# A change to a kernel

A Trainium2 kernel in raw Bass. Each change is traced through the code before it is run; then its result is given, and at the end why.

## The inputs

From the reference program:

~~~python
D_MODEL = 1024
BATCH = 1
SEQ = 256
DEPTH = 1
DEC_BATCH = 1
DEC_SEQ = 1024
PAST_LEN = 256
GRID_W = 64
N_DIR = 2
HG_WIDTH = 512
HG_HEADS = 4
HG_DK = 128
HG_DV = HG_WIDTH // HG_HEADS
HG_CHUNK = 16
LRU_WIDTH = 512
LRU_BLOCKS = 8
LRU_BLOCK = LRU_WIDTH // LRU_BLOCKS
LRU_C = 8.0
CONV_W = 4
CONV_LEFT = 2
D_FF = 4 * D_MODEL
EPS = 1e-6
POS_BASE = 10000.0
HG_QF = N_DIR * HG_HEADS * HG_DK
SPLITS = (HG_QF, 2 * HG_QF, 2 * HG_QF + HG_WIDTH, 2 * HG_QF + 2 * HG_WIDTH,
          2 * HG_QF + 2 * HG_WIDTH + LRU_WIDTH)
IN_COLS = 2 * HG_QF + 2 * HG_WIDTH + 2 * LRU_WIDTH
MIX_WIDTH = HG_WIDTH + LRU_WIDTH
kernel_name = "hybrid_hgrn2_rglru_diffusion_step"
_drawn_inputs = setup_inputs
def setup_inputs(seed: int = 0) -> dict:
    key = jax.random.key(seed)
    ks = jax.random.split(key, 26)
    def nrm(k, shape, s):
        return jax.random.normal(k, shape, jnp.float32) * s
    a8 = jax.random.uniform(ks[20], (DEPTH, N_DIR, LRU_WIDTH), jnp.float32, minval=0.9, maxval=0.999)
    a = a8 ** (1.0 / LRU_C)
    lam = jnp.log(a) - jnp.log1p(-a)
    return {
        'x_prompt': nrm(ks[0], (BATCH, SEQ, D_MODEL), 1.0),
        'x_sample': nrm(ks[1], (DEC_BATCH, DEC_SEQ, D_MODEL), 1.0),
        'c': nrm(ks[2], (DEC_BATCH, D_MODEL), 1.0),
        'state_hgrn': nrm(ks[3], (DEC_BATCH, DEPTH, N_DIR, HG_HEADS, HG_DK, HG_DV), 0.3),
        'state_rglru': nrm(ks[4], (DEC_BATCH, DEPTH, N_DIR, LRU_WIDTH), 0.5),
        'c_ctx': nrm(ks[5], (D_MODEL,), 1.0),
        'w_ada': nrm(ks[6], (DEPTH, D_MODEL, 6 * D_MODEL), 0.5 * D_MODEL ** -0.5),
        'b_ada': nrm(ks[7], (DEPTH, 6 * D_MODEL), 0.02),
        'norm1_gain': 1.0 + nrm(ks[8], (DEPTH, D_MODEL), 0.02),
        'norm2_gain': 1.0 + nrm(ks[9], (DEPTH, D_MODEL), 0.02),
        'w_in': nrm(ks[10], (DEPTH, D_MODEL, IN_COLS), D_MODEL ** -0.5),
        'hg_lb_logits': nrm(ks[11], (DEPTH + 1, N_DIR, HG_HEADS, HG_DK), 0.5),
        'hg_norm_gain': 1.0 + nrm(ks[12], (DEPTH, HG_HEADS, HG_DV), 0.02),
        'conv_w': nrm(ks[13], (DEPTH, CONV_W, LRU_WIDTH), CONV_W ** -0.5),
        'conv_b': nrm(ks[14], (DEPTH, LRU_WIDTH), 0.02),
        'lru_wa': nrm(ks[15], (DEPTH, N_DIR, LRU_BLOCKS, LRU_BLOCK, LRU_BLOCK), LRU_BLOCK ** -0.5),
        'lru_ba': nrm(ks[16], (DEPTH, N_DIR, LRU_WIDTH), 0.02),
        'lru_wx': nrm(ks[17], (DEPTH, N_DIR, LRU_BLOCKS, LRU_BLOCK, LRU_BLOCK), LRU_BLOCK ** -0.5),
        'lru_bx': nrm(ks[18], (DEPTH, N_DIR, LRU_WIDTH), 0.02),
        'lru_lambda': lam,
        'w_out': nrm(ks[21], (DEPTH, MIX_WIDTH, D_MODEL), MIX_WIDTH ** -0.5),
        'w_ff1': nrm(ks[22], (DEPTH, D_MODEL, D_FF), D_MODEL ** -0.5),
        'w_ff2': nrm(ks[23], (DEPTH, D_FF, D_MODEL), D_FF ** -0.5),
        'final_gain': 1.0 + nrm(ks[24], (D_MODEL,), 0.02),
    }
def setup_inputs(seed=0):
    import zlib
    import numpy as np
    out = dict(_drawn_inputs(seed))
    spreads = {}
    factors = {'state_hgrn': 64.0,
     'state_rglru': 3.594,
     'norm1_gain': 3.32,
     'norm2_gain': 18.345,
     'hg_norm_gain': 23.437,
     'lru_ba': 21.96,
     'lru_bx': 8.0,
     'final_gain': 24.529}
    for name, (base, spread) in spreads.items():
        noise = np.random.default_rng([zlib.crc32(name.encode()), seed]).standard_normal(out[name].shape)
        drawn = base * np.exp(spread * noise) if base else spread * noise
        out[name] = __import__('jax').numpy.asarray(drawn.astype(out[name].dtype))
    for name, factor in factors.items():
        out[name] = (out[name] * factor).astype(out[name].dtype)
    return out
~~~

## The kernel

This version passes the check below. Parts that the changes do not touch are left out, as marked.

~~~python
import concourse.bass as bass
from concourse import mybir
from contextlib import ExitStack
F32 = mybir.dt.float32
F32R = mybir.dt.float32r
I32 = mybir.dt.int32
ALU = mybir.AluOpType
ACT = mybir.ActivationFunctionType
P = 128
D_MODEL = 1024
CTX, LAT = 256, 1024
TOKENS = CTX + LAT
GRID_W = 64
KT = D_MODEL // P
IN_BLOCKS, FF_BLOCKS, ADA_BLOCKS = 32, 32, 48
HEADS, DIRS = 4, 2
CHUNKS = TOKENS // P
CTX_CHUNKS = CTX // P
# ... lines 19 to 31 left out
    VEC[_name] = _at
    _at += _n
# ... lines 34 to 40 stand in the diff
AREA = BASE + 3328
class Ctx:
    pass
def ds(at, n=1):
    return bass.ds(at, n)
def peeled(eng, n, body):
    body(0)
    with eng.Fori(1, n) as i:
        body(i)
def first(i):
    return isinstance(i, int) and i == 0
def is_last(h):
    return isinstance(h, int) and h == HEADS - 1
def wait_apart(g, eng, sem, value):
    eng.wait_ge(sem, value)
    eng.wait_ge(g.constants_ready, 1)
# ... lines 57 to 63 left out
        last = nc.tensor.matmul(bank[32 * j:32 * j + 2, 0:n], g.cond_s[:, k, :], tile[:, j * n:(j + 1) * n],
                                start=(k == 0), stop=(k == KT - 1))
# ... lines 66 to 76 left out
def modulation_and_input(nc, g, a):
    ctx = ExitStack()
    with ctx:
        sem = lambda n: ctx.enter_context(nc.semaphore(n))
# ... lines 81 to 90 left out
        x_in = [sem(f"x_in{c}") for c in range(CHUNKS)]
        turned, moved, squared, halved, added, summed = (
            sem(n) for n in ("turned", "moved", "squared", "halved", "added", "summed"))
        rooted, rstd_ready, spread, rstd_all_ready = (
            sem(n) for n in ("rooted", "rstd_ready", "spread", "rstd_all_ready"))
# ... lines 96 to 99 left out
        EARLY_CHUNKS = 6
# ... lines 101 to 160 left out
        def _(pe):
# ... lines 162 to 169 left out
            def sums(c):
                pe.wait_ge(added, c + 1)
                part = int(c >= EARLY_CHUNKS)
# ... lines 173 to 217 left out
        def _(dve):
# ... lines 219 to 222 left out
            def move(c):
# ... lines 224 to 231 left out
                for r in range(2):
                    row = 2 * (c - CTX_CHUNKS) + r
# ... lines 234 to 370 left out
def split_weights(nc, act, dve, i, s, ring):
    if act is not None:
# ... lines 373 to 375 left out
        nc.scalar.activation(ring.hi[:, s, :], ring.raw[:, s, :], ACT.Copy).then_inc(ring.hi_ready[s], 1)
# ... lines 377 to 380 left out
class Ring:
    def __init__(self, nc, name, kb, sem=None, raw_slots=2):
        if sem is not None:
            two = lambda n: [sem(f"{name}{n}{s}") for s in range(2)]
# ... lines 385 to 392 left out
(S_SELF, S_LEVELS, S_HALF32, S_HALF64, S_KEYS, S_ADD, S_ADD2, S_OUT, S_OUT2, S_SUM, S_SPREAD) = (
    0, 1, 6, 7, 8, 9, 10, 11, 12, 13, 14)
# ... lines 395 to 405 left out
LATE_BANKS = (2, 4, 5, 6, 7)
STATE_ORDER = ((0, 0), (1, 0), (0, 1), (1, 2), (0, 2), (1, 1))
class Banks:
# ... lines 409 to 418 stand in the diff
        uses += [("lru", d, ax, b) for d in range(DIRS) for ax in range(2) for b in range(3)]
        self.where, self.count = {}, dict.fromkeys(MIX_BANKS, 0)
        for i, name in enumerate(uses):
# ... lines 422 to 426 left out
    def bank(self, name):
        return self.where[name][0]
    def wait_free(self, eng, h, name):
        b, n = self.where[name]
        eng.wait_ge(self.free[b], h * self.count[b] + n + 1)
    def wait_full(self, eng, h, name):
        b, n = self.where[name]
        eng.wait_ge(self.full[b], h * self.count[b] + n + 1)
    def wait_read(self, eng, h, name):
        b, n = self.where[name]
        eng.wait_ge(self.free[b], h * self.count[b] + n + 2)
    def filled(self, ins, name):
        ins.then_inc(self.full[self.bank(name)], 1)
    def read(self, ins, name):
        ins.then_inc(self.free[self.bank(name)], 1)
# ... lines 442 to 462 left out
class FeedForward:
    SHIFT = slice(CTX, CTX + 2)
    HALF = LAT // 2
# ... lines 466 to 475 left out
    TURN_BANKS = ((1, 2), (5, 6))
# ... lines 477 to 480 left out
    def __init__(self, nc, g, a, sem):
        self.nc, self.g, self.a = nc, g, a
        kb = lambda n: n + 0.125
        both = lambda n, shape, lo, hi: (at(nc, n + "_raw", shape, F32, lo), at(nc, n + "_lo", shape, F32R, lo),
# ... lines 485 to 489 left out
        half = [P, KT // 2, self.HALF]
# ... lines 491 to 516 left out
        self.inverted, self.spread, self.rstd_ready, self.xa = own(
            "inverted", "spread", "rstd_ready", "xa")
# ... lines 519 to 536 left out
        self.read, self.scaled, self.relu, self.made, self.stored = (
            four(n) for n in ("read", "scaled", "relu", "made", "stored"))
# ... lines 539 to 557 left out
    def bank(self, i):
        return self.g.bank[self.BANK_OF[i]]
# ... lines 560 to 786 left out
    def vector_pair(self, dve, p, q, last=False):
# ... lines 788 to 828 left out
    def scalar_pair(self, act, p, q, last=False):
# ... lines 830 to 857 left out
    def sync_pair(self, sp, p, q, last=False):
# ... lines 859 to 944 left out
    def place(self, u, last=False):
# ... lines 946 to 954 left out
    def y_banks(self, i):
        pairs = self.TURN_BANKS if i < 8 else ((3, 4), (7, 0))
# ... lines 957 to 959 left out
        last = self.PAIRS - 1
# ... lines 961 to 1049 left out
    def tensor(self, pe, late_added):
# ... lines 1051 to 1057 left out
        def group(n, tiles, following, last=False, between=lambda u: None):
            for u in range(self.UNITS):
# ... lines 1060 to 1064 left out
                for i, (f, slot, turn) in enumerate(tiles):
# ... lines 1066 to 1068 left out
                    ins = exact_product(nc, self.unit_bank(u)[:, 0:tn], self.down[slot][2][:, cols], self.down[slot][1][:, cols],
# ... lines 1070 to 1085 left out
        def turns(u):
            for i in range(CHUNKS):
                if self.turn_after(i) == u:
                    turn(i)
# ... lines 1090 to 1092 left out
    def vector(self, dve):
# ... lines 1094 to 1141 left out
        def add(n, u, last=False):
# ... lines 1143 to 1165 left out
        def scale(i):
# ... lines 1167 to 1171 left out
            for half in range(2):
                part = slice(half * D_MODEL // 2, (half + 1) * D_MODEL // 2)
                nc.vector.scalar_tensor_tensor(self.y[:, order[i], part], self.y_banks(i)[half][:, :], self.y_rstd[:, i:i + 1],
                                               self.gain[:, part], ALU.mult, ALU.mult).then_inc(self.y_scaled, 1)
# ... lines 1176 to 1189 left out
def small_constants(nc, dve, g, small, done, from_act):
    count = [0]
    def link(ins):
        count[0] += 1
        ins.then_inc(done, 1)
# ... lines 1195 to 1219 left out
def projections_and_mixers(nc, g, a):
    ctx = ExitStack()
    with ctx:
        ctx.enter_context(nc.cleanup_on_exit())
        sem = lambda n: nc.alloc_semaphore("mx_" + n)
        two = lambda n: [sem(f"{n}{s}") for s in range(2)]
        buf = lambda n, shape, kb, dt=F32: at(nc, "mx_" + n, shape, dt, kb + 0.125)
        row = [P, TOKENS]
        norm = FirstNorm(nc, g, sem)
        ring, spilled = g.in_ring, sem("spilled")
        raw_in, lo_ready, used = ring.raw_in, ring.lo_ready, ring.used
# ... lines 1231 to 1239 stand in the diff
        v_tok = buf("v_tok", [P, CHUNKS, P], at_row(8))
        k_tok = [buf("k_tok0", [P, CHUNKS, P], at_row(9)), buf("k_tok1", [P, CHUNKS, P], at_row(10))]
        state = [buf("state0", [P, CHUNKS, P], at_row(11)), buf("state1", [P, CHUNKS, P], at_row(12))]
        lx, lg = buf("lx", row, at_row(13)), buf("lg", row, at_row(14))
        o_sq, o_gain = buf("o_sq", row, at_row(1)), buf("o_gain", row, at_row(3))
        xc = buf("xc", row, at_row(4))
        r = [buf("r0", row, at_row(5)), buf("r1", row, at_row(9))]
        ig = [buf("ig0", row, at_row(8)), buf("ig1", row, at_row(10))]
        dec, sq = buf("dec", row, at_row(11)), buf("sq", row, at_row(12))
        tiles = {T_LX: lx, T_LG: lg, T_V: v, T_GATE: gate, T_Q0: q[0], T_F0: f[0], T_Q1: q[1], T_F1: f[1]}
        diag = buf("diag", [P, CHUNKS, 32], 197)
# ... lines 1251 to 1255 left out
        masks = buf("masks", [P, MASKS, 32], 201.5)
        small = buf("small", [P, 16, 8], 203)
        bias, bias_ready = buf("bias", [P, 2, 2], 203.5), sem("bias_ready")
# ... lines 1259 to 1269 left out
        late_lo = [buf("late_lo0", row, at_row(7), F32R), buf("late_lo1", row, at_row(14), F32R)]
        tile_hi = buf("tile_hi", row, at_row(8), F32R)
        lb, one_lb, neg_lb = (small[:, i, :] for i in range(3))
        ada_in, conditioned, rows_ready, rows_turned, mod_done = (
            two("ada_in"), sem("conditioned"), sem("rows_ready"), sem("rows_turned"), sem("mod_done"))
        amp_ready = sem("amp_ready")
        stored = two("stored")
        unit_full, staged = two("unit_full"), two("staged")
        bk = Banks(sem)
        tile_in = {t: sem(f"tile_in{t}") for t in SPILLED}
        const_in, states_in, lru_w_in = sem("const_in"), sem("states_in"), sem("lru_w_in")
# ... lines 1281 to 1286 stand in the diff
            sem("head_done"), sem("head_stored"), sem("tile_done"), sem("tile_stored"), sem("last_stored"),
            sem("lru_stored"))
        conv, lru_exp, ix_ready, gap_ready, gap_root, u_ready, scanned, lg_ready = (
            sem("conv"), sem("lru_exp"), sem("ix_ready"), sem("gap_ready"), sem("gap_root"), sem("u_ready"),
            sem("scanned"), sem("lg_ready"))
        early_in = [sem(f"early_in{b}") for b in range(3)]
        x_in = two("x_in")
        out_in = [sem(f"out_in{i}") for i in range(3)]
        out_hi_ready, out_lo_ready = sem("out_hi_ready"), sem("out_lo_ready")
        early_full, early_added, late_full, late_added = (
# ... lines 1297 to 1315 stand in the diff
                    if u >= SLOTS - LEAD:
                        with_step(h, u, last, h, u + LEAD - SLOTS)
                    elif first(h):
                        project(h, u, last)
                    else:
                        with_step(h, u, last, h - 1, u + LEAD)
            for h in range(HEADS):
# ... lines 1323 to 1330 stand in the diff
        def _(sp):
            def load_tile(h, t):
# ... lines 1333 to 1346 left out
            def load_x(m):
                sp.dma_start(g.x[:, m, :], g.x_scratch[:, m * TOKENS:(m + 1) * TOKENS]).then_inc(x_in[m % 2], 16)
# ... lines 1349 to 1370 left out
            def project(h, u, last):
                load_tiles(h, u)
                if last and u == 22:
                    for s in range(2):
                        sp.wait_ge(lo_ready[s], IN_BLOCKS // 2)
                    load_x(0)
                    sp.wait_ge(conditioned, IN_BLOCKS - 1)
                    sp.dma_start(out_raw[0][:, :], a["w_out"][0, :, :]).then_inc(out_in[0], 16)
                    sp.wait_ge(head_stored, (HEADS - 1) * 32)
                    sp.wait_ge(tile_stored, (HEADS - 1) * 32)
                if last and u in (22, 23):
                    sp.wait_ge(unit_full[u - 22], IN_BLOCKS)
                    load_early(u - 22)
                j = u // 3
                if u % 3 == 0 and not (first(h) and j == 0):
                    if j + 1 < PER_HEAD:
                        load_modulation(h, j + 1)
                    elif not last:
                        load_modulation(h + 1, 0)
                if u % 3 == 1:
                    if first(h) and j == 0:
                        pass
                    elif j + 2 < PER_HEAD:
                        load_weights(h, j + 2)
                    elif not last:
                        load_weights(h + 1, j + 2 - PER_HEAD)
            def mix(h, step):
                if step == 5:
# ... lines 1399 to 1407 left out
                    for ax, w in enumerate(("lru_wa", "lru_wx")):
                        for half in range(2):
                            part = slice(64 * half, 64 * half + 64)
# ... lines 1411 to 1470 left out
        def _(act):
# ... lines 1472 to 1483 left out
            def project(h, u, last):
# ... lines 1485 to 1508 left out
                if b == 0:
                    nc.scalar.activation(bias[:, s, :], g.bank[unit_bank(h, u)][:, CTX:CTX + 2], ACT.Copy).then_inc(bias_ready, 1)
# ... lines 1511 to 1524 left out
                if u == 14:
                    if first(h):
                        act.wait_ge(small_dve, SMALL_STEPS)
                    for d in range(DIRS):
                        act.wait_ge(tile_in[(T_F0, T_F1)[d]], h * 16 + 16)
                        nc.scalar.activation(f[d][:, :], f[d][:, :], ACT.Sigmoid).then_inc(sig_ready, 1)
                if last and u == 22:
                    act.wait_ge(stored[0], HEADS * 32)
                    out_weights(0)
                if u == 18:
                    act.wait_ge(tile_in[T_GATE], h * 16 + 16)
                    nc.scalar.activation(gate[:, :], gate[:, :], ACT.Silu).then_inc(gate_ready, 1)
# ... lines 1537 to 1548 stand in the diff
                        rows, cols = slice(32 * j, 32 * j + 32), slice(32 * (j ^ 1), 32 * (j ^ 1) + 32)
                        ins = nc.scalar.activation(
                            scores[rows, :, cols], g.bank[bk.bank(("half32",))][rows, 0:CHUNKS * 32].rearrange(
                                "p (c t) -> p c t", t=32), ACT.Copy)
                    bk.read(ins, ("half32",))
                if step == S_HALF64:
                    for part in range(2):
                        bk.wait_full(act, h, ("half64", part))
                        for j in range(2):
                            rows, cols = slice(64 * j, 64 * j + 64), slice(64 * (1 - j), 64 * (1 - j) + 64)
                            ins = nc.scalar.activation(
                                scores[rows, 5 * part:5 * part + 5, cols],
# ... lines 1561 to 1567 stand in the diff
                    ins.then_inc(placed, 1)
                if step == S_KEYS:
                    for d, n in STATE_ORDER:
                        c0, kc = GROUPS[n]
                        to_sbuf(h, ("kt", d, n), flat(k_tok[d], c0, kc), kc * P)
# ... lines 1573 to 1594 left out
                if step == S_GATES:
                    act.wait_ge(head_done, h + 1)
                    nc.scalar.activation(late_hi[0][:, :], gate[:, :], ACT.Copy).then_inc(late_hi_ready, 1)
                if step in (S_GATES + 1, S_GATES + 4):
                    d = (step - S_GATES) // 4
                    if d:
                        act.wait_ge(scanned, h * 7 + 2)
# ... lines 1602 to 1620 left out
            def out_weights(m):
                i = out_slot(m)
                act.wait_ge(out_in[i], (m + 1) // 2 * 16 if m else 16)
                nc.scalar.activation(out_hi[i][:, :], out_raw[i][:, :], ACT.Copy).then_inc(out_hi_ready, 1)
            def out(step):
# ... lines 1626 to 1633 left out
                if step == S_LATE_WEIGHTS:
                    act.wait_ge(late_in, 32)
                    nc.scalar.activation(late_w_hi[:, :, :, :], late_raw[:, :, :, :], ACT.Copy
                                         ).then_inc(late_w_hi_ready, 1)
            norm.scalar(act)
            turns(act, project, mix, out)
            for s in range(2):
                act.wait_ge(stored[s], HEADS * 32)
        @block.tensor
# ... lines 1643 to 1649 stand in the diff
                if not (first(h) and u < 6):
                    if b == 0:
                        pe.wait_ge(lo_ready[s], i + 1)
                    if b == 2:
                        pe.wait_ge(staged[s], i * 3 + 1)
                    elif s == 1:
                        pe.wait_ge(staged[0], i * 3 + b + 2)
# ... lines 1657 to 1670 stand in the diff
                    modulation(h, j)
            def modulation(h, j):
# ... lines 1673 to 1676 left out
            def turn_rows(h):
                pe.wait_ge(rows_ready, h * 4 + 4)
                for b in range(2):
# ... lines 1680 to 1706 stand in the diff
                    for n, (c0, kc) in enumerate(GROUPS):
                        transpose(h, ("vt", n), v, c0, kc)
                if step == S_SELF:
                    bk.wait_free(pe, h, ("diag",))
                    pe.wait_ge(q_ready, h * 2 + 2)
                    pe.wait_ge(kf_ready, h * 4 + 4)
                    for c in range(CHUNKS):
                        for j in range(4):
                            for d in range(DIRS):
                                ins = nc.tensor.matmul(
                                    g.bank[bk.bank(("diag",))][32 * j:32 * j + 32, c * 32:(c + 1) * 32],
# ... lines 1718 to 1727 stand in the diff
                            ins = nc.tensor.matmul(g.bank[bk.bank(("half32",))][32 * j:32 * j + 32, c * 32:(c + 1) * 32],
                                                   blocks(k[d], c, 32, j), blocks(q[d], c, 32, j ^ 1),
# ... lines 1730 to 1736 stand in the diff
                        for c in range(5):
                            for d in range(DIRS):
                                ins = nc.tensor.matmul(g.bank[bk.bank(name)][64 * d:64 * d + 64, c * 64:(c + 1) * 64],
                                                       blocks(k[d], 5 * part + c, 64, d),
                                                       blocks(q[d], 5 * part + c, 64, 1 - d), start=True, stop=True)
                        bk.filled(ins, name)
                if step == S_KEYS:
                    pe.wait_ge(qk_ready, h * QK_N + QK_N)
                    for d, n in STATE_ORDER:
                        transpose(h, ("kt", d, n), k[d], *GROUPS[n])
                if step in (S_ADD, S_ADD2):
                    for d, n in (STATE_ORDER[:4], STATE_ORDER[4:])[step - S_ADD]:
                        c0, kc = GROUPS[n]
                        name = ("ds", d, n)
                        bk.wait_read(pe, h, ("kt", d, n))
                        bk.wait_free(pe, h, name)
                        for c in range(kc):
                            ins = nc.tensor.matmul(g.bank[bk.bank(name)][:, c * P:(c + 1) * P], k_tok[d][:, c0 + c, :],
                                                   v_tok[:, c0 + c, :], start=True, stop=True)
                        bk.filled(ins, name)
                if step in (S_OUT, S_OUT2):
                    pe.wait_ge(placed, h + 1)
                    pe.wait_ge(states_in, h * 32 + 32)
                    for n in ((0,), (1, 2))[step - S_OUT]:
# ... lines 1761 to 1764 left out
                        for c in range(kc):
# ... lines 1766 to 1769 left out
                            ins = nc.tensor.matmul(out, state[1][:, c0 + c, :], q[1][:, at_c], start=False, stop=True)
# ... lines 1771 to 1787 left out
            def out(step):
                for u in early_units(step):
# ... lines 1790 to 1800 left out
                    for i, k in enumerate(EARLY):
                        ins = exact_product(nc, g.bank[u % 2][:, 0:n], out_hi[i_out][:, k * P:(k + 1) * P],
                                            out_lo[i_out][:, k * P:(k + 1) * P], early_block(early_hi, b)[:, i, :],
                                            early_block(early_lo, b)[:, i, :], i == 0, i == 5)
                    ins.then_inc(early_full, 1)
                    if u == 0:
# ... lines 1807 to 1813 stand in the diff
                j, b = divmod(u, 3)
                if b == 0 and not (last and j == PER_HEAD - 1) and not (first(h) and j < 2):
                    split_weights(nc, None, dve, h * (PER_HEAD // 2) + (j + 1) // 2, 1 - j % 2, ring)
                if first(h) and u == 0:
                    split_weights(nc, None, dve, 1, 0, ring)
                if first(h) and u == S_SMALL:
                    small_constants(nc, dve, g, small, small_dve, small_act)
                if u == 1 and not first(h):
                    modulation_columns(h - 1)
                if last and u == 23:
                    out_weights(0)
                if u in (15, 18):
                    if not first(h):
                        if u == 15:
                            dve.wait_ge(ix_ready, h * 2)
                        else:
                            dve.wait_ge(tile_done, h)
                    for d in ((0,), (1,))[u // 18]:
                        at_h = ds(h + 4 * d)
                        dve.wait_ge(sig_ready, h * 2 + d + 1)
                        nc.vector.tensor_scalar(k[d][:, :], f[d][:, :], neg_lb[:, at_h], one_lb[:, at_h],
                                                ALU.mult, ALU.add).then_inc(kf_ready, 1)
                        nc.vector.tensor_scalar(f[d][:, :], f[d][:, :], one_lb[:, at_h], lb[:, at_h],
                                                ALU.mult, ALU.add).then_inc(kf_ready, 1)
            def modulation_columns(h):
                dve.wait_ge(rows_turned, h + 1)
                modulation_add(nc, g, g.bank[2], REST, 16 + h * PER_HEAD, 2).then_inc(mod_done, 1)
# ... lines 1841 to 1867 stand in the diff
                    bk.wait_full(dve, h, name)
                    if n:
# ... lines 1870 to 1872 left out
                    for i, (c, into) in enumerate(todo):
# ... lines 1874 to 1876 left out
                        ins = nc.vector.scalar_tensor_tensor(
                            last_state[d][:, :] if into is None else state[d][:, into, :], state[d][:, c, :],
# ... lines 1879 to 1882 left out
                        else:
                            ins.then_inc(state_step, 1)
# ... lines 1885 to 1889 left out
            def convolve(h, taps):
                for tap in taps:
                    if tap == CONV_LEFT:
                        nc.vector.tensor_scalar(xc[:, :], lx[:, :], g.v("conv_w", h + 4 * tap), g.v("conv_b", h),
                                                ALU.mult, ALU.add).then_inc(conv, 1)
# ... lines 1895 to 1902 left out
            def scan(h, d):
                dve.wait_ge(gap_root, h * 2 + d + 1)
                dve.wait_ge(ix_ready, h * 2 + d + 1)
                nc.vector.tensor_tensor(ig[d][:, :], ig[d][:, :], sq[:, :], ALU.mult).then_inc(u_ready, 1)
                dve.wait_ge(u_ready, h * 2 + d + 1)
                for t0, tn, c in SEGS:
                    view = lambda t: t[:, t0:t0 + tn] if d == 0 else t[:, t0:t0 + tn][:, ::-1]
                    nc.vector.tensor_tensor_scan(view(r[d]), view(dec), view(ig[d]),
                                                 g.v("h0", h + 4 * d) if c else 0.0, ALU.mult, ALU.add
                                                 ).then_inc(scanned, 1)
            def mix(h, step):
                if step == S_SELF:
                    bk.wait_full(dve, h, ("diag",))
                    for d in range(DIRS):
                        dve.wait_ge(kf_ready, h * 4 + 2 * d + 2)
                        nc.vector.tensor_tensor(q[d][:, :], q[d][:, :], f[d][:, :], ALU.mult).then_inc(qk_ready, 1)
# ... lines 1919 to 1921 left out
                    if not first(h):
                        dve.wait_ge(scanned, h * 7)
                    nc.vector.memset(state[0][:, 0, :], 0.0).then_inc(states_zero, 1)
                    nc.vector.memset(state[1][:, CTX_CHUNKS - 1, :], 0.0).then_inc(states_zero, 1)
                if S_LEVELS <= step < S_LEVELS + LEVELS:
                    one_level(h, step - S_LEVELS)
                if step == S_KEYS:
                    nc.vector.tensor_copy(head_vecs[:, 0:4], g.vecs[:, VEC["ba"]:VEC["ba"] + 16].rearrange(
                        "p (n t) -> p n t", t=HEADS)[:, :, ds(h)].rearrange("p n a -> p (n a)")).then_inc(vecs_ready, 1)
                    nc.vector.tensor_copy(head_vecs[:, 4:5], g.v("hg_gain", h)).then_inc(vecs_ready, 1)
                    nc.vector.tensor_copy(head_vecs[:, 5:9], small[:, 3:5, :].rearrange(
                        "p n (d t) -> p (n d) t", t=HEADS)[:, :, ds(h)].rearrange("p n a -> p (n a)")
# ... lines 1934 to 1940 stand in the diff
                if step == S_OUT:
                    wait_evicted(dve, h, T_LX)
# ... lines 1943 to 1945 left out
                if step == S_SPREAD:
# ... lines 1947 to 1950 left out
                    for n, (t0, tn) in enumerate(TOK_BLOCKS):
                        bk.wait_read(dve, h, ("out", n))
                        dve.wait_ge(rstd_ready, h * 6 + n + 1)
                        nc.vector.tensor_tensor(o_gain[:, t0:t0 + tn], o_gain[:, t0:t0 + tn], root[:, t0:t0 + tn],
                                                ALU.mult).then_inc(rstd_ready, 1)
                    dve.wait_ge(rstd_ready, h * 6 + 6)
                    nc.vector.tensor_tensor(gate[:, :], o_gain[:, :], gate[:, :], ALU.mult).then_inc(head_done, 1)
# ... lines 1958 to 1961 left out
                if step in (S_GATES + 1, S_GATES + 3):
# ... lines 1963 to 1965 left out
                    nc.vector.tensor_tensor(ig[d][:, :], ig[d][:, :], xc[:, :], ALU.mult).then_inc(ix_ready, 1)
# ... lines 1967 to 1973 left out
                if step == S_GATES + 5:
                    scan(h, 1)
                    dve.wait_ge(scanned, h * 7 + 4)
                    for d, t in ((0, CTX - 1), (1, 0)):
                        nc.vector.tensor_copy(new_lru[:, ds(h + 4 * d)], r[d][:, t:t + 1]).then_inc(scanned, 1)
                if step == S_GATES + 6:
                    dve.wait_ge(scanned, h * 7 + 6)
                    nc.vector.tensor_tensor(r[0][:, :], r[0][:, :], r[1][:, :], ALU.add).then_inc(scanned, 1)
                    dve.wait_ge(scanned, h * 7 + 7)
                    dve.wait_ge(lg_ready, h + 1)
                    nc.vector.tensor_tensor(lg[:, :], r[0][:, :], lg[:, :], ALU.mult).then_inc(tile_done, 1)
# ... lines 1985 to 1999 left out
            def out(step):
                if step == LEAD + 1:
                    modulation_columns(HEADS - 1)
                    dve.wait_ge(mod_done, HEADS)
                    nc.vector.scalar_tensor_tensor(g.amp2[:, :, :], g.mod[:, 32:40, :], 1.0,
                                                   g.v("norm2", 0, 8).unsqueeze(2).broadcast_to([P, 8, 2]),
                                                   ALU.add, ALU.mult).then_inc(amp_ready, 1)
# ... lines 2007 to 2031 left out
def rest_of_projection_and_feed_forward(nc, g, a, late):
    ctx = ExitStack()
    with ctx:
        sem = lambda n: ctx.enter_context(nc.semaphore("ff_" + n))
# ... lines 2036 to 2050 left out
        def _(pe):
            for u in range(OUT_UNITS):
# ... lines 2053 to 2056 left out
                for j in range(2):
                    ins = exact_product(nc, g.bank[LATE_BANKS[u % len(LATE_BANKS)]][:, 0:n], late_w_hi[:, m, j, :],
                                        late_w_lo[:, m, j, :], late_hi[j][:, t0:t0 + n], late_lo[j][:, t0:t0 + n],
                                        j == 0, j == 1)
                ins.then_inc(late_full, 1)
# ... lines 2062 to 2065 left out
        def _(dve):
            for u in range(OUT_UNITS):
# ... lines 2068 to 2071 left out
                nc.vector.scalar_tensor_tensor(xs, g.bank[LATE_BANKS[u % len(LATE_BANKS)]][:, 0:n], g.m(16 + m, int(b > 0)), xs,
                                               ALU.mult, ALU.add).then_inc(late_added, 1)
# ... lines 2074 to 2077 left out
def backbone_step(nc, a):
    g = Ctx()
    low = [BASE]
    def const(name, shape, dtype=F32):
        size = 4
# ... lines 2083 to 2113 left out
    with ctx:
        g.constants_ready = ctx.enter_context(nc.semaphore("constants_ready"))
        g.bank = [ctx.enter_context(nc.psum_tensor(f"bank{b}", [P, 512], F32)) for b in range(8)]
        sem = lambda n: ctx.enter_context(nc.semaphore(n))
# ... lines 2118 to 2120 left out
def shape_constants():
    import numpy as np
    key, query = np.arange(P)[:, None] % 32, np.arange(32)[None, :]
    masks = [key == query]
    for level in range(MASKED):
# ... lines 2126 to 2132 stand in the diff
    def table(n):
        angle = np.arange(n, dtype=np.float32)[:, None] * omega
        both = np.concatenate([np.sin(angle), np.cos(angle)], 1)
        return both.reshape(n, 4, P).transpose(2, 1, 0).reshape(P, 4 * n)
    pos = np.concatenate([table(LAT // GRID_W), table(GRID_W)], 1).astype(np.float32)
    return {"ident": np.eye(P, dtype=np.float32), "masks": np.ascontiguousarray(masks), "pos": np.ascontiguousarray(pos)}
# ... lines 2139 to 2174 left out
~~~

## The check

Each version is built for the chip and then run in the instruction-level simulator with its race detector on. The run must end, and the outputs must be finite and agree with the reference within bounds. A version can fail by a data race, a semaphore race, a deadlock, NaN or inf, wrong values, a read of memory that it has not written, or a refusal by the build. The simulator fills memory that was never written with NaN and refuses most reads of bytes that still belong to an earlier tile.

## Change 1, to the kernel above

~~~diff
--- before.py
+++ after.py
@@ -34,7 +34,7 @@
 NVEC = _at
 LEVELS = 7
 MASKED = 5
-MASKS = 1 + DIRS * MASKED
+MASKS = 1 + MASKED
 POS_COLS = 4 * (LAT // GRID_W) + 4 * GRID_W
 KB = 1024
 BASE = 16512
@@ -409,10 +409,9 @@
     def __init__(self, sem):
         uses = [("diag",)]
         for l in range(MASKED):
-            uses += [("level", l, 0)]
             if l + S_LEVELS == S_TURN:
                 uses += [("vt", n) for n in range(3)]
-            uses += [("level", l, 1)]
+            uses += [("level", l)]
         uses += [("half32",), ("half64", 0), ("half64", 1)]
         uses += [("kt", d, n) for d, n in STATE_ORDER] + [("ds", d, n) for d, n in STATE_ORDER]
         uses += [("out", n) for n in range(3)] + [("sum", n) for n in range(3)]
@@ -1231,9 +1230,14 @@
         stage = buf("stage", [P, 2, TOKENS], 104)
         ada_raw = buf("ada_raw", [P, 2, D_MODEL], 114)
         at_row = lambda i: 122 + 5 * i
-        q = [buf("q0", row, at_row(0)), buf("q1", row, at_row(2))]
-        f = [buf("f0", row, at_row(1)), buf("f1", row, at_row(3))]
-        k = [buf("k0", row, at_row(4)), buf("k1", row, at_row(5))]
+        qfk = buf("qfk", [P, 6, TOKENS], at_row(0))
+        ROW_Q1, ROW_F0, ROW_Q0, ROW_F1, ROW_K0, ROW_K1 = range(6)
+        q = [qfk[:, ROW_Q0, :], qfk[:, ROW_Q1, :]]
+        f = [qfk[:, ROW_F0, :], qfk[:, ROW_F1, :]]
+        k = [qfk[:, ROW_K0, :], qfk[:, ROW_K1, :]]
+        def in_rows(row, column, *dims):
+            return bass.AP(qfk, row * TOKENS + column, [[6 * TOKENS, P]] + [list(d) for d in dims])
+        k_mixed = buf("k_mixed", row, at_row(9))
         v = buf("v", row, at_row(6))
         scores = buf("scores", [P, CHUNKS, P], at_row(6))
         gate = buf("gate", row, at_row(7))
@@ -1281,6 +1285,7 @@
         zeroed, states_zero, small_act, small_dve = sem("zeroed"), sem("states_zero"), sem("small_act"), sem("small_dve")
         sig_ready, q_ready, gate_ready = sem("sig_ready"), sem("q_ready"), sem("gate_ready")
         kf_ready, qk_ready, tot_ready, placed = sem("kf_ready"), sem("qk_ready"), sem("tot_ready"), sem("placed")
+        mixed_ready = sem("mixed_ready")
         state_step, squared, rstd_ready, vecs_ready = (
             sem("state_step"), sem("squared"), sem("rstd_ready"), sem("vecs_ready"))
         head_done, head_stored, tile_done, tile_stored, last_stored, lru_stored = (
@@ -1297,19 +1302,16 @@
             sem("early_full"), sem("early_added"), sem("late_full"), sem("late_added"))
         late_in, late_w_hi_ready, late_w_lo_ready, late_hi_ready, late_lo_ready = (
             sem("late_in"), sem("late_w_hi_ready"), sem("late_w_lo_ready"), sem("late_hi_ready"), sem("late_lo_ready"))
-        QK_N = 2 + LEVELS * DIRS * 2
+        QK_N = 2 + LEVELS * DIRS
         def spills(h, t):
             return (h * 2 + SPILLED[t]) * 16
         def wait_evicted(eng, h, t):
             eng.wait_ge(staged[t % 2], (h * (PER_HEAD // 2) + t // 2) * 3 + 3)
-        def qk_count(level, d):
-            return 1 + d if level == 0 else 2 + (2 * (level - 1) + d) * 2 + 2
-        def turns(eng, project, mix, out, half=None):
+        def qk_count(level):
+            return 2 + DIRS * level
+        def turns(eng, project, mix, out):
             def with_step(h, u, last, h_mix, step):
-                if half is None:
-                    project(h, u, last)
-                else:
-                    project(h, u, last, lambda: half(h_mix, step))
+                project(h, u, last)
                 mix(h_mix, step)
             def turn(h, last):
                 for u in range(SLOTS):
@@ -1323,8 +1325,6 @@
                 turn(h, is_last(h))
             for step in range(LEAD, SLOTS):
                 out(step)
-                if half is not None:
-                    half(HEADS - 1, step)
                 mix(HEADS - 1, step)
         block = ctx.enter_context(nc.Block())
         @block.sync
@@ -1537,12 +1537,27 @@
                     for d in range(DIRS):
                         wait_evicted(act, h, (T_Q0, T_Q1)[d])
                         nc.scalar.activation(q[d][:, :], q[d][:, :], ACT.Silu).then_inc(q_ready, 1)
+            def mix_keys(h, level):
+                size = 2 ** level
+                half = [(2 * size, TOKENS // (2 * size)), (1, size)]
+                nc.scalar.activation(bass.AP(k_mixed, 0, [[TOKENS, P], [size, 2]] + [list(d) for d in half]),
+                                     in_rows(ROW_K0, 0, ((ROW_K1 - ROW_K0) * TOKENS + size, 2), *half), ACT.Copy
+                                     ).then_inc(mixed_ready, 1)
             def mix(h, step):
+                if step == S_SELF:
+                    act.wait_ge(kf_ready, h * 4 + 4)
+                    if not first(h):
+                        act.wait_ge(scanned, h * 7)
+                    mix_keys(h, 0)
                 if step == S_TURN:
                     if not first(h):
                         act.wait_ge(tile_stored, h * 32)
                     for n, (c0, kc) in enumerate(GROUPS):
                         to_sbuf(h, ("vt", n), flat(v_tok, c0, kc), kc * P)
+                if S_LEVELS <= step < S_LEVELS + MASKED - 1:
+                    level = step - S_LEVELS
+                    act.wait_ge(qk_ready, h * QK_N + qk_count(level) + 1)
+                    mix_keys(h, level + 1)
                 if step == S_HALF32:
                     bk.wait_full(act, h, ("half32",))
                     for j in range(4):
@@ -1561,7 +1576,7 @@
                                 g.bank[bk.bank(("half64", part))][rows, 0:320].rearrange("p (c t) -> p c t", t=64),
                                 ACT.Copy)
                         bk.read(ins, ("half64", part))
-                    bk.wait_read(act, h, ("level", MASKED - 1, 1))
+                    bk.wait_read(act, h, ("level", MASKED - 1))
                     for j in range(4):
                         rows = slice(32 * j, 32 * j + 32)
                         ins = nc.scalar.activation(scores[rows, :, rows], diag[rows, :, :], ACT.Copy)
@@ -1643,7 +1658,7 @@
         def _(pe):
             def blocks(tensor, c, size, j):
                 return tensor[:, c * P + size * j:c * P + size * j + size]
-            def project(h, u, last, between=lambda: None):
+            def project(h, u, last):
                 j, b = divmod(u, 3)
                 s, i = j % 2, h * (PER_HEAD // 2) + j // 2
                 t0, n = TOK_BLOCKS[b]
@@ -1657,14 +1672,10 @@
                     elif not first(i):
                         pe.wait_ge(staged[1], (i - 1) * 3 + b + 2)
                     for kt in range(KT):
-                        if kt == KT // 2:
-                            between()
                         ins = exact_product(nc, g.bank[u % 2][:, 0:(CTX + 2, 512, 512)[b]], ring.hi[:, s, kt * P:(kt + 1) * P],
                                             ring.lo[:, s, kt * P:(kt + 1) * P], norm.moving(g.h_hi, kt, b),
                                             norm.moving(g.h_lo, kt, b), kt == 0, kt == KT - 1)
                     ins.then_inc(used[s] if b == 2 else unit_full[b], 1)
-                else:
-                    between()
                 if u == 0 and not first(h):
                     turn_rows(h - 1)
                 if b == 2 and not (first(h) and j == 0):
@@ -1680,27 +1691,24 @@
                     last = nc.tensor.transpose(g.bank[2][:, REST + b * P:REST + (b + 1) * P],
                                                g.mod_rows[:, b * P:(b + 1) * P], g.ident[:, :])
                 last.then_inc(rows_turned, 1)
-            def square_scores(h, name):
-                d = name[2]
-                for c in range(CHUNKS):
-                    for j in range(4):
-                        ins = nc.tensor.matmul(g.bank[bk.bank(name)][32 * j:32 * j + 32, c * 32:(c + 1) * 32],
-                                               blocks(k[d], c, 32, j), blocks(q[d], c, 32, j), start=True, stop=True)
-                bk.filled(ins, name)
             def transpose(h, name, src, c0, kc):
                 bk.wait_free(pe, h, name)
                 for c in range(kc):
                     ins = nc.tensor.transpose(g.bank[bk.bank(name)][:, c * P:(c + 1) * P],
                                               src[:, (c0 + c) * P:(c0 + c + 1) * P], g.ident[:, :])
                 bk.filled(ins, name)
-            def level_scores(h, level, d):
-                name = ("level", level, d)
+            def level_scores(h, level):
+                name, size = ("level", level), 2 ** level
                 bk.wait_free(pe, h, name)
-                pe.wait_ge(qk_ready, h * QK_N + qk_count(level, d))
-                square_scores(h, name)
-            def half_mix(h, step):
-                if S_LEVELS <= step < S_LEVELS + MASKED:
-                    level_scores(h, step - S_LEVELS, 0)
+                pe.wait_ge(mixed_ready, h * MASKED + level + 1)
+                pe.wait_ge(qk_ready, h * QK_N + qk_count(level))
+                for c in range(CHUNKS):
+                    for j in range(4):
+                        queries = in_rows(ROW_Q1, c * P + 32 * j, (2 * size, 16 // size),
+                                          ((ROW_Q0 - ROW_Q1) * TOKENS + size, 2), (1, size))
+                        ins = nc.tensor.matmul(g.bank[bk.bank(name)][32 * j:32 * j + 32, c * 32:(c + 1) * 32],
+                                               blocks(k_mixed, c, 32, j), queries, start=True, stop=True)
+                bk.filled(ins, name)
             def mix(h, step):
                 if step == S_TURN:
                     wait_evicted(pe, h, T_V)
@@ -1718,10 +1726,10 @@
                                     blocks(k[d], c, 32, j), blocks(q[d], c, 32, j), start=(d == 0), stop=(d == 1))
                     bk.filled(ins, ("diag",))
                 if S_LEVELS <= step < S_LEVELS + MASKED:
-                    level_scores(h, step - S_LEVELS, 1)
+                    level_scores(h, step - S_LEVELS)
                 if step == S_HALF32:
                     bk.wait_free(pe, h, ("half32",))
-                    pe.wait_ge(qk_ready, h * QK_N + qk_count(MASKED, 1))
+                    pe.wait_ge(qk_ready, h * QK_N + qk_count(MASKED))
                     for c in range(CHUNKS):
                         for j in range(4):
                             d = j % 2
@@ -1730,7 +1738,7 @@
                                                    start=True, stop=True)
                     bk.filled(ins, ("half32",))
                 if step == S_HALF64:
-                    pe.wait_ge(qk_ready, h * QK_N + qk_count(MASKED + 1, 1))
+                    pe.wait_ge(qk_ready, h * QK_N + qk_count(MASKED + 1))
                     for part in range(2):
                         name = ("half64", part)
                         bk.wait_free(pe, h, name)
@@ -1807,7 +1815,7 @@
                         turn_rows(HEADS - 1)
             norm.first_products(pe, FIRST_BANKS, lambda s, b: used[s] if b == 0 else unit_full[(0, 0, 1)[b]])
             modulation(0, 0)
-            turns(pe, project, mix, out, half_mix)
+            turns(pe, project, mix, out)
         @block.vector
         def _(dve):
             def project(h, u, last):
@@ -1841,27 +1849,27 @@
             def one_level(h, level):
                 size = 2 ** level
                 pairs = TOKENS // (2 * size)
-                for d in range(DIRS):
-                    for name in ([("level", level, d)], [("half32",)], [("half64", 0), ("half64", 1)]
-                                 )[max(0, level - MASKED + 1)]:
-                        bk.wait_full(dve, h, name)
-                    totals = f[d][:, :].rearrange("p (n two s) -> p n two s", two=2, s=size)
-                    if level:
-                        dve.wait_ge(tot_ready, h * 14 + 2 * (level - 1) + d + 1)
-                    for t, half in ((q[d], 1 - d), (k[d], d)):
-                        part = t[:, :].rearrange("p (n two b) -> p n two b", two=2, b=size)[:, :, half, :]
-                        nc.vector.tensor_tensor(part, part, totals[:, :, 1 - half, 0:1].broadcast_to([P, pairs, size]),
-                                                ALU.mult).then_inc(qk_ready, 1)
-                    dve.wait_ge(qk_ready, h * QK_N + qk_count(level + 1, d))
-                    if level < MASKED:
-                        bk.wait_read(dve, h, ("level", level, 0) if d else ("level", level - 1, 1) if level else ("diag",))
-                    nc.vector.tensor_tensor(totals[:, :, 0, 0], totals[:, :, 0, 0], totals[:, :, 1, 0], ALU.mult
-                                            ).then_inc(tot_ready, 1)
-                    if level < MASKED:
-                        name, mask = ("level", level, d), 1 + 2 * level + d
-                        bk.read(nc.vector.copy_predicated(
-                            diag[:, :, :], masks[:, mask:mask + 1, :].bitcast(I32).broadcast_to([P, CHUNKS, 32]),
-                            g.bank[bk.bank(name)][:, 0:CHUNKS * 32].rearrange("p (c t) -> p c t", t=32)), name)
+                for name in ([("level", level)], [("half32",)], [("half64", 0), ("half64", 1)])[max(0, level - MASKED + 1)]:
+                    bk.wait_full(dve, h, name)
+                if level:
+                    dve.wait_ge(tot_ready, h * LEVELS + level)
+                half = [(2 * size, pairs), (1, size)]
+                keys = in_rows(ROW_K0, 0, ((ROW_K1 - ROW_K0) * TOKENS + size, 2), *half)
+                queries = in_rows(ROW_Q1, 0, ((ROW_Q0 - ROW_Q1) * TOKENS + size, 2), *half)
+                spread = [(2 * size, pairs), (0, size)]
+                key_totals = in_rows(ROW_F0, size, ((ROW_F1 - ROW_F0) * TOKENS - size, 2), *spread)
+                query_totals = in_rows(ROW_F1, size, ((ROW_F0 - ROW_F1) * TOKENS - size, 2), *spread)
+                nc.vector.tensor_tensor(keys, keys, key_totals, ALU.mult).then_inc(qk_ready, 1)
+                nc.vector.tensor_tensor(queries, queries, query_totals, ALU.mult).then_inc(qk_ready, 1)
+                dve.wait_ge(qk_ready, h * QK_N + qk_count(level + 1))
+                both = lambda column: in_rows(ROW_F0, column, ((ROW_F1 - ROW_F0) * TOKENS, DIRS), (2 * size, pairs))
+                nc.vector.tensor_tensor(both(0), both(0), both(size), ALU.mult).then_inc(tot_ready, 1)
+                if level < MASKED:
+                    name, mask = ("level", level), 1 + level
+                    bk.wait_read(dve, h, ("level", level - 1) if level else ("diag",))
+                    bk.read(nc.vector.copy_predicated(
+                        diag[:, :, :], masks[:, mask:mask + 1, :].bitcast(I32).broadcast_to([P, CHUNKS, 32]),
+                        g.bank[bk.bank(name)][:, 0:CHUNKS * 32].rearrange("p (c t) -> p c t", t=32)), name)
             def states(h, order):
                 for d, n in order:
                     name = ("ds", d, n)
@@ -1934,7 +1942,7 @@
                                           ).then_inc(vecs_ready, 1)
                 if step == S_ADD:
                     dve.wait_ge(states_in, h * 32 + 32)
-                    dve.wait_ge(tot_ready, h * 14 + 14)
+                    dve.wait_ge(tot_ready, h * LEVELS + LEVELS)
                     states(h, STATE_ORDER[:4])
                 if step == S_ADD2:
                     states(h, STATE_ORDER[4:])
@@ -2126,7 +2134,7 @@
         size = 2 ** level
         same = key // (2 * size) == query // (2 * size)
         key_right, query_right = key // size % 2 == 1, query // size % 2 == 1
-        masks += [same & ~key_right & query_right, same & key_right & ~query_right]
+        masks += [same & (key_right != query_right)]
     masks = np.stack(masks, 1).astype(np.float32)
     quarter = D_MODEL // 4
     omega = (1.0 / (np.float32(10000.0) ** (np.arange(quarter, dtype=np.float32) / np.float32(quarter)))).astype(np.float32)
~~~

### Trace

**1. Hunks.**
- `MASKS` 11 → 6.
- `Banks.uses`: one ("level", l) per level.
- `qfk` [128, 6, 1280] replaces q, f, k in rows Q1, F0, Q0, F1, K0, K1. New `in_rows`; new `k_mixed` at `at_row(9)`.
- New semaphore `mixed_ready`.
- `QK_N` 30 → 16; `qk_count(level)` = 2 + 2·level; the `half` hook goes.
- ACT: `mix_keys` at S_SELF and at levels 0..3.
- ACT: `wait_read` on ("level", 4).
- PE: `between`, `square_scores`, `half_mix` go; `level_scores` uses `k_mixed` and a strided `queries`.
- DVE: `one_level` is rewritten with both directions fused; `tot_ready` has 7 increments per head.
- Masks are merged per level.

**2. Layout.** A row is 1280·4 B = 5 KiB, so `qfk` spans `at_row(0)` to `at_row(5)`, as before. q0 and q1 swap rows 0 and 2; f and k keep theirs. The printed aliases `o_sq` (1), `o_gain` (3), `xc` (4) and `r0` (5) do not sit on rows 0 or 2. Lines 1251 to 1255 and 1259 to 1269 are left out. SBUF does not grow.

**3. Access patterns.** Dim 0 steps one full row, 6·1280 = 7680, and later dims stay in the partition. The Trainium skill, "SBUF — State Buffer", requires this and limits steps to a 16-bit field.
- The largest step is 2560 + 64.
- `keys` at size 64: offset 5120, last element 5120 + 1344 + 9·128 + 63 = 7679, in bounds.
- `query_totals`: offset 3840 + size, step −2560 − size, reaching 1280, row F0.
- `k_mixed` destination at size 16: 16 + 39·32 + 15 = 1279. All 1280 columns are written.
- The moving `queries` at c = 9, j = 3, size 16: 1248 + 2576 + 15 = 3839, the end of row Q0, with 1·2·16 = 32 columns.
- Each pattern has three free dims, within the 4-D layout named there.

**4. Values.**
- `k_mixed`: left halves come from K0, right halves from K1.
- `queries`: left from Q1, right from Q0.
- Key left × query right gives k0·q0 (old d = 0 mask); key right × query left gives k1·q1 (old d = 1 mask). The merged mask selects exactly those two.
- Old scaling: q0 right × f0 left total, k0 left × f0 right, q1 left × f1 right, k1 right × f1 left. New `key_totals` is (F0 right, F1 left) and `query_totals` is (F1 right, F0 left). Both match.

**5. Counts.**
- `qk_ready`: 2 at S_SELF plus 2·7 = 16 = `QK_N`. After level l it is 4 + 2l = `qk_count(l+1)`. HALF32 waits 12, HALF64 14, S_KEYS 16.
- `tot_ready`: 7 per head; level l waits h·7 + l; S_ADD waits h·7 + 7.
- `mixed_ready`: 1 + 4 = 5 per head; PE waits h·5 + l + 1. For h = 3, l = 4 that is 20, which is reached.

**6. Does a wait of qk_count + 1 identify the keys multiply?** ACT at level 0 waits h·16 + 3. The increments are q0·f (1), q1·f (2), keys (3), queries (4), all from DVE in queue order. Keys precedes queries, so 3 is the keys write. At level 3 the wait is 9, again keys. One engine produces them all, so the value has one meaning.

**7. ACT overwriting `k_mixed` while PE reads it.** `mix_keys(l+1)` follows keys(l), which follows `bk.wait_full(dve, h, ("level", l))`. PE's last matmul of level l raises that, and matmuls complete in order per the Trainium skill, "TensorE: Matmul & The Clock Gate". Closed through DVE.

**8. DVE scaling k while ACT reads it.** keys(l) writes K0 and K1 after `wait_full(level l)`, and PE filled that bank after `mixed_ready` ≥ h·5 + l + 1. So `mix_keys(l)` has finished. For levels 5 and 6, `mix_keys(4)` ended before level 4 filled. The next head's `tensor_scalar` into k comes later on DVE than `wait_full(level 4)`.

**9. Queries read by PE.** PE level l waits `qk_count(l)`, covering queries(l−1) or the S_SELF products. DVE queries(l) follows `wait_full(level l)`. Same-engine hazards:
- keys(l) after keys(l−1) is covered by `dve.wait_ge(qk_ready, … qk_count(level + 1))` in the earlier level.
- The totals update follows the same wait.
- At level 0, the order after q·f runs through PE's wait on h·16 + 2.

**10. Row 9 aliases: `k_tok0`, `r1`, `k_mixed`.**
- The first write waits `scanned` ≥ h·7. The seventh increment is `r[0] + r[1]`, the last read of r1; the copies to `new_lru` are increments 5 and 6.
- PE's earlier-head reads of `k_tok0` at S_ADD and S_ADD2 precede the writes of r1 and so precede that point.
- ACT writes `k_tok0` at S_KEYS after PE's "kt" transposes, which wait `qk_ready` 16. PE's last `k_mixed` read has completed long before.
- For h = 0 and the last head, the other tenants of row 9 (early or late buffers) are in left-out lines.
- `mix_keys` writes every column before PE's first read under that name.

**11. Can the new ACT waits deadlock?** At S_SELF ACT waits `kf_ready` h·4 + 4. DVE raises it in `project` at u = 15 and 18, after `sig_ready` from ACT at u = 14. PE already waits on this value at S_SELF, in the same `turns` slot. `scanned` ≥ h·7 comes from step S_GATES + 6 of head h−1. DVE waits on this value in its own S_SELF, so DVE issues it in an earlier slot, and its ACT input (`gap_root`) belongs to earlier slots. The values of LEAD, SLOTS and S_TURN are left out.

The level chain runs ACT mix(l) → PE project, level l → DVE keys(l) → ACT mix(l+1). ACT's wait sits after its `project(u)`, so the unit of slot u is evacuated first. PE's `project(u+1)` needs `staged` from older units. DVE's `project(u)` splits weights on `hi_ready` from ACT's `project` in the same or an earlier slot, ahead of ACT's block. No cycle appears.

**12. S_TURN slot.** In PE's `mix` the "vt" transposes come before `level_scores`, and `uses` now lists "vt" before ("level", l), which agrees. ACT evacuates "vt" before its new `qk_ready` wait, so a level bank freed by a "vt" read is freed in time. The bank assignment in lines 422 to 426 is left out; the counts derive from `uses`.

**13. Removed blocks.** `half_mix` carried only its `wait_free` and `qk_ready` waits for d = 0, and `level_scores` repeats them. `wait_read` on the previous level or "diag" still precedes each `copy_predicated` into `diag`. It now comes after the totals multiply, which touches only f. ACT's copy of `diag` waits on the read of ("level", 4).

**14. Weighing.** Values, counts, bounds and orderings all close on printed lines. The riskiest new access is ACT's write of `k_mixed` over `r1`, closed by `act.wait_ge(scanned, h * 7)`. Next is the overwrite between levels, closed by `act.wait_ge(qk_ready, h * QK_N + qk_count(level) + 1)`. Residual risk lies in unseen aliases of rows 0, 2 and 9 and in the build's handling of the hand-made patterns. The forecast is a pass.

Verdict before the run: it passes the check (chance of passing: 70 in 100).

### Result

The version passed the check. It also gave the right result on a Trainium2 chip.

## Why change 1 passed

A near version read memory that it had not written, or went out of bounds:

~~~text
RuntimeError: Attempt to read data for sbuf tensor mx_qfk_497 (id: 52) accessed memory that's potentially conflicting with
  - mx_k0_495 (line 76, 
~~~

From that version to this one:

~~~diff
--- before.py
+++ after.py
@@ -1231,11 +1231,11 @@
         ada_raw = buf("ada_raw", [P, 2, D_MODEL], 114)
         at_row = lambda i: 122 + 5 * i
-        q = [buf("q0", row, at_row(2)), buf("q1", row, at_row(0))]
-        f = [buf("f0", row, at_row(1)), buf("f1", row, at_row(3))]
-        k = [buf("k0", row, at_row(4)), buf("k1", row, at_row(5))]
-        mixed_rows = buf("qfk", [P, 6, TOKENS], at_row(0))
+        qfk = buf("qfk", [P, 6, TOKENS], at_row(0))
         ROW_Q1, ROW_F0, ROW_Q0, ROW_F1, ROW_K0, ROW_K1 = range(6)
+        q = [qfk[:, ROW_Q0, :], qfk[:, ROW_Q1, :]]
+        f = [qfk[:, ROW_F0, :], qfk[:, ROW_F1, :]]
+        k = [qfk[:, ROW_K0, :], qfk[:, ROW_K1, :]]
         def in_rows(row, column, *dims):
-            return bass.AP(mixed_rows, row * TOKENS + column, [[6 * TOKENS, P]] + [list(d) for d in dims])
+            return bass.AP(qfk, row * TOKENS + column, [[6 * TOKENS, P]] + [list(d) for d in dims])
         k_mixed = buf("k_mixed", row, at_row(9))
         v = buf("v", row, at_row(6))
~~~

The fused instructions read two rows at once through `in_rows`, so they need one tensor spanning rows Q1 to K1. The easiest place to break was the name under which those bytes are written. In the passing version `q`, `f` and `k` are slices such as `qfk[:, ROW_K0, :]`, and `in_rows` builds `bass.AP(qfk, ...)`. Each write to `k[d]`, `q[d]` or `f[d]` is therefore a write to `qfk`, and the strided reads find bytes owned by the tensor they name.

The near version kept `buf("k0", row, at_row(4))` as its own tensor and laid `qfk` over it. The `tensor_scalar` into `k[d]` wrote under `k0`, and the read under `qfk` was refused: "read data for sbuf tensor mx_qfk_497" conflicting with "mx_k0_495". The reading instruction is not named. It is likely `mix_keys(h, 0)`, the first read of `in_rows(ROW_K0, ...)`.

The rule comes from the check and the message: most reads of bytes that still belong to another tile are refused. The addresses and waits are equal in both versions, so harm on a chip is unlikely for the near version (not run).

The new write of `k_mixed` over `r1` is ordered by `act.wait_ge(scanned, h * 7)`, and its overwrite between levels by the wait on `qk_count(level) + 1`.

The trace in hindsight. Steps 5 to 10 carried the forecast, and their counts recount correctly. The trace never tested the risk the near version shows: step 1 notes that `qfk` replaces q, f, k, but only `k_mixed` gets the check of who writes under which name.

Step 3: "The largest step is 2560 + 64" holds on recount. `ROW_F1 - ROW_F0` is 2, so `query_totals` at size 64 steps −2624 and the magnitude stands. "Each pattern has three free dims" is not exact: `both`, in the totals update, has two. Two fit the layout as well, so nothing rests on it.

Steps 2, 10, 11 and 12 rested on left-out lines: aliases of rows 0, 2 and 9, LEAD, SLOTS, S_TURN and the bank assignment. The pass settles those, and that the build accepts the hand-made patterns.

To carry over. When separate buffers are fused so that one access pattern spans them, check that every write whose bytes the pattern reads goes through the same tensor that the pattern names. Most reads through a second tensor laid over the same addresses, of bytes last written under the first, are refused by the simulator.
